# A change to a kernel

A Trainium2 kernel in raw Bass. Each change is traced through the code before it is run; then its result is given, and at the end why.

## The inputs

From the reference program:

~~~python
D_MODEL = 1024
BATCH = 1
SEQ = 256
DEPTH = 2
D_SSD = D_MODEL
SSD_HEADDIM = 64
SSD_HEADS = D_SSD // SSD_HEADDIM
SSD_GROUPS = 4
HEADS_PER_GROUP = SSD_HEADS // SSD_GROUPS
SSD_STATE = 128
CHUNK = 128
CONV_WIDTH = 3
CONV_XBC = D_SSD + 2 * SSD_GROUPS * SSD_STATE
D_SC = D_MODEL
SC_GROUPS = 16
D_MIX = D_SSD + D_SC
D_FF = ((8 * D_MODEL // 3 + 255) // 256) * 256
RMS_EPS = 1e-5
DT_MIN = 1e-3
DT_MAX = 1e-1
IN_COLS = D_SSD + CONV_XBC + 2 * SSD_HEADS + 3 * D_SC
SPLIT_POINTS = (D_SSD,
                D_SSD + CONV_XBC,
                D_SSD + CONV_XBC + SSD_HEADS,
                D_SSD + CONV_XBC + 2 * SSD_HEADS,
                D_SSD + CONV_XBC + 2 * SSD_HEADS + D_SC,
                D_SSD + CONV_XBC + 2 * SSD_HEADS + 2 * D_SC)
_first_inputs = first_inputs
_narrow_inputs = first_inputs
CONV_CH = D_MODEL // 2
CONV_WIDTH_2 = 31
DIFF_QK_DIM = 64
DIFF_V_DIM = 2 * DIFF_QK_DIM
DIFF_HEADS = D_MODEL // 256
MOBA_HEAD_DIM = 64
MOBA_TOPK = 3
def setup_inputs(seed=0):
    out = dict(first_inputs(seed))
    for name, value in second_inputs(seed + 1).items():
        if name != "x":
            out[name + "_2"] = value
    return out
def setup_inputs(seed=0):
    import zlib
    import numpy as np
    out = dict(_drawn_inputs(seed))
    spreads = {}
    factors = {'b_gate_2': 8.0,
     'conv_b_2': 8.0,
     'conv_ln_g_2': 199.419,
     'conv_ln_b_2': 200.0,
     'lam_q1_2': 6.345,
     'lam_k1_2': 8.0,
     'lam_q2_2': 7.489,
     'lam_k2_2': 200.0,
     'diff_subln_g_2': 200.0,
     'b_ff1_2': 7.892,
     'b_ff2_2': 2.874}
    for name, (base, spread) in spreads.items():
        noise = np.random.default_rng([zlib.crc32(name.encode()), seed]).standard_normal(out[name].shape)
        drawn = base * np.exp(spread * noise) if base else spread * noise
        out[name] = __import__('jax').numpy.asarray(drawn.astype(out[name].dtype))
    for name, factor in factors.items():
        out[name] = (out[name] * factor).astype(out[name].dtype)
    return out
~~~

## The kernel

This version passes the check below. Parts that the changes do not touch are left out, as marked.

~~~python
import math
from contextlib import ExitStack
import numpy as np
import concourse.bass as bass
from concourse import mybir
SEQ = 256
D = 1024
P = 128
DEPTH = 2
TOK = SEQ // P
EPS = 1e-5
HEADS = 16
# ... lines 13 to 28 left out
RAW = 3
SPL = 2
RING = 4
P1 = {}
_at = 0
for _name, _n in (("xbc_w", 48), ("xbc_b", 16), ("norm1", 8), ("norm2", 8), ("ssd_norm", 8), ("sc_w", 24),
                  ("dt_bias", 1), ("a_exp", 1), ("ffn_w", 132), ("ffn_b", 44), ("d_skip", 8)):
    P1[_name] = _at
# ... lines 37 to 80 left out
class Chain:
    def __init__(self, engine, sem):
        self.engine, self.sem, self.n = engine, sem, 0
    def __call__(self, instruction):
        instruction.then_inc(self.sem, 1)
        self.n += 1
        return self.n
    def sync(self, n=None):
        if self.n:
            self.engine.wait_ge(self.sem, self.n if n is None else n)
    def restart(self):
        self.sync()
        self.engine.sem_clear(self.sem)
        self.n = 0
def chunks_first(a):
# ... lines 96 to 100 left out
    out.insert(DT_CHUNK, ("dt", w_in, 0, 8, COL_DT, 128))
# ... lines 102 to 146 left out
P1_LATE = P1["ffn_w"]
# ... lines 148 to 151 left out
DT_CHUNK = 1
# ... lines 153 to 160 left out
def build(nc, a, consts, out):
# ... lines 162 to 164 left out
    with ExitStack() as ctx:
# ... lines 166 to 168 left out
            return ctx.enter_context(nc.semaphore(name))
        raw = sb("raw_weights", [P, RAW, 2048])
        whi = sb("weights_hi", [P, SPL, 2048], f32r)
        wlo = sb("weights_lo", [P, SPL, 2048], f32r)
        nh = sb("input_hi", [P, 8, SEQ], f32r)
        nl = sb("input_lo", [P, 8, SEQ], f32r)
        hidh = sb("hidden_hi", [P, 16, SEQ], f32r)
        hidl = sb("hidden_lo", [P, 16, SEQ], f32r)
        h = sb("residual", [P, TOK, D])
        sqb = sb("squares", [P, 8, SEQ])
        n_tok = sqb[:].rearrange("p a t -> p (a t)").rearrange("p (t d) -> p t d", t=TOK)
        kc = sb("constants", [P, NKC])
        pall1 = sb("params_first", [P, DEPTH, NP1])
        pall2 = sb("params_second", [P, DEPTH, NP2])
        pc1 = sb("params_first_layer", [P, NP1])
        pc2 = sb("params_second_layer", [P, NP2])
        in_cols = sb("input_norm_columns", [P, DEPTH, 2, 8])
        in_col = sb("input_norm_layer", [P, 2, 8])
        stats = sb("norm_statistics", [P, TOK, 2, 6])
        norm_small = sb("norm_small", [P, 6, TOK])
        skips = sb("skips", [P, DEPTH, HEADS])
        mean_var = sb("norm_mean_var", [P, TOK, 2])
# ... lines 191 to 197 stand in the diff
        with ExitStack() as c0:
            prow = sb("param_rows", [P, 16, P], c=c0)
            prow2 = sb("param_rows_second", [P, 4, P], c=c0)
            lamv = sb("lambda_vectors", [P, 4, DEPTH, 64], c=c0)
        with ExitStack() as c1:
            xdt = sb("x_times_dt", [P, 2, TOK, D], c=c1)
            xbc = sb("xbc", [P, XBC_TILES, SEQ], c=c1)
            zz = sb("z_gate", [P, 8, SEQ], c=c1)
            scores = sb("masked_scores", [P, GROUPS, 768], c=c1)
            decay = sb("decay", [P, 2, 768], c=c1)
            dtok = sb("dt_and_a_tokens", [P, 4, 32], c=c1)
        with ExitStack() as c2:
            gates = sb("gates", [P, 24, SEQ], c=c2)
            qk = sb("queries_keys", [P, 16, SEQ], c=c2)
            vtok = sb("values_tokens", [P, TOK, D], c=c2)
            hpad = sb("conv_padded", [P, 4, SEQ + TAPS - 1], c=c2)
            cacc = sb("conv_sums", [P, 4, SEQ], c=c2)
        cs_tok = diag[:, 2, :].rearrange("p (k e) -> p k e", k=4)
        fcol = diag[:, 3, 0:32].rearrange("p (i k) -> p i k", i=2)
        yb = diag[:, 4:8, :].rearrange("p (m a) b -> p m (a b)", m=2)
        ln1_rows, ff2_row = qk[:, 8:16, :].rearrange("p a t -> p (a t)").rearrange("p (s d) -> p s d", d=D), vtok[:, 0, :]
        scale_rows = gates[:].rearrange("p a t -> p (a t)").rearrange("p (s d) -> p s d", d=D)
        dts = sqb[0:32, 0:5, :]
        dta = sqb[0:32, 5:7, :]
# ... lines 222 to 235 left out
        rows2_zero, lam_exp, rstd_ready, var_ready, root_ready, half_ready, n_first = sem("rows2_zero"), sem("lam_exp"), sem("rstd_ready"), sem("var_ready"), sem("root_ready"), sem("minus_half_ready"), sem("first_tokens_scaled")
# ... lines 237 to 248 left out
        dt_dve, dt_act, dta_ready = sem("dt_dve"), sem("dt_act"), sem("dta_ready")
# ... lines 250 to 269 left out
        pool_chain, pool_added = sem("pool_chain"), sem("pool_added")
# ... lines 271 to 277 left out
        def p1(name, i=0):
            return pc1[:, P1[name] + i:P1[name] + i + 1]
# ... lines 280 to 302 left out
        def _(sp):
            def scale_row(dst, src, done):
                sp.dma_start(dst, src.to_broadcast([P, D])).then_inc(done, 16)
# ... lines 306 to 331 left out
            for l in range(DEPTH):
                cx = l * C1
                for c, (_, view, k0, nk, col, n) in enumerate(list1):
# ... lines 335 to 338 left out
                    if l == 0 and c == RAW - 1:
                        sp.wait_ge(zero_ready, 1)
                        fetch(nc.sync, skips[:], a["d_skip"].unsqueeze(0).to_broadcast([P, DEPTH, HEADS]), skip_loaded)
# ... lines 342 to 347 left out
                if l == DEPTH - 1:
# ... lines 349 to 355 left out
                    for i, name in enumerate(("lam_q1_2", "lam_k1_2", "lam_q2_2", "lam_k2_2")):
                        fetch(nc.sync, lamv[:, i], a[name].unsqueeze(0).to_broadcast([P, DEPTH, 64]), lam_loaded)
# ... lines 358 to 401 left out
        def _(pe):
# ... lines 403 to 508 left out
            for l in range(DEPTH):
# ... lines 510 to 551 left out
                def rows(p):
                    if p == 0:
                        pe.wait_ge(sc_ready, l * 4 + 2)
                    for d in range(2):
                        t = slice(d * SEQ, (d + 1) * SEQ)
                        for i in range(2):
                            e, r = 16 * d + 2 * p + i, slice(64 * i, 64 * i + 64)
                            last = mm(acc[i][:, t], one_hot[r, e:e + 1].to_broadcast([64, P]), sums[r, t], start=True, stop=True)
# ... lines 560 to 596 left out
                for c in range(1, 25):
                    if c == DT_CHUNK:
# ... lines 599 to 602 left out
                    if c == 5:
                        pe.wait_ge(dta_ready, l + 1)
                        pe.sem_inc(waited, 1)
                        for i in range(2):
                            for t in range(TOK):
                                k = 2 * i + t
                                last = nc.tensor.transpose(acc[0][:, k * 32:(k + 1) * 32], dta[:, i, t * P:(t + 1) * P],
# ... lines 610 to 780 left out
                for q in range(4):
                    half = q % 2
                    pe.wait_ge(ring_free, ux + (U2_WO + 2 * half + 2))
                    pe.wait_ge(mp_split, l * 4 + 2 + 2 * (q // 2))
                    gemm_out(36 + q, cx, ring[2 * half:2 * half + 2], 4 * (q // 2), q < 2, q >= 2, out_mid if q >= 2 else None)
                keep_clock(12, acc[3])
                turned(l * 2 + (2 * DEPTH + 1))
                u = U2_FF
                gemm_paced(C2_FF, cx, u, ux, ring[u % RING], l * 16 + (16 * DEPTH + 8))
                for j in range((FF2_PAIRS - 1) // 3):
                    for i in range(3):
                        c, x = C2_FF + 1 + 2 * i, cx + j * 6
                        v = U2_FF + 1 + i
                        pe.wait_ge(ring_free, ux + j * 3 + (v + 2))
                        gemm(c, x, None, ux, [ring[1 + i]], 8, 256, nh, nl)
                        pe.wait_ge(hid_ready, l * FF2_PAIRS + j * 3 + (DEPTH * FF_PAIRS + i + 1))
                        down(c + 1, x, 8 + 2 * i, i == 0 and j == 0).then_inc(chunk_done, 1)
                pe.wait_ge(hid_ready, l * FF2_PAIRS + (DEPTH * FF_PAIRS + FF2_PAIRS))
                down_last(C2 - 1, cx, 8)
                keep_clock(14, ring[3])
        @block.gpsimd
        def _(pool):
# ... lines 803 to 808 stand in the diff
                    pool.wait_ge(var_ready, r * 2 + t + 1)
                    nc.gpsimd.tensor_tensor(norm_small[:, 3, t:t + 1], norm_small[:, 2, t:t + 1], minus_half[:, 0:1], ALU.pow).then_inc(root_ready, 1)
# ... lines 811 to 817 stand in the diff
            pool.wait_ge(zero_ready, 3)
            for i in range(2):
                rows = slice(64 * i, 64 * i + 64)
# ... lines 821 to 827 stand in the diff
                    roots(k // 2 - 1)
                    roots(k // 2)
# ... lines 830 to 835 stand in the diff
            roots(2 * DEPTH - 1)
            pool.wait_ge(lam_loaded, 16 * 4)
            chain(nc.gpsimd.tensor_tensor(lamv[:, 0:4:2], lamv[:, 0:4:2], lamv[:, 1:4:2], ALU.mult))
            chain.sync()
            for n in (32, 16, 8, 4, 2):
                chain(nc.gpsimd.tensor_tensor(lamv[:, 0:4:2, :, 0:n], lamv[:, 0:4:2, :, 0:n], lamv[:, 0:4:2, :, n:2 * n], ALU.add))
                chain.sync()
            nc.gpsimd.tensor_tensor(small[:, 8:8 + 2 * DEPTH].rearrange("p (l i) -> p i l", i=2), lamv[:, 0:4:2, :, 0], lamv[:, 0:4:2, :, 1], ALU.add).then_inc(lam_done, 1)
            roots(2 * DEPTH)
            pool.wait_ge(lam_exp, 1)
            e = small[:, 0:2 * DEPTH].rearrange("p (l i) -> p l i", i=2)
            lam, subln = pall2[:, :, P2["lam"]], pall2[:, :, P2["subln"]]
            chain(nc.gpsimd.tensor_tensor(lam, e[:, :, 0], e[:, :, 1], ALU.subtract))
            chain(nc.gpsimd.tensor_tensor(subln, subln, K("one_less_lambda", 2), ALU.mult))
            chain.sync()
            nc.gpsimd.tensor_tensor(lam, lam, K("lambda_init", 2), ALU.add).then_inc(p_ready, 1)
            chain.restart()
            for l in range(DEPTH):
                spread_roots(4 * DEPTH + 2 * l, 8)
                spread_roots(4 * DEPTH + 2 * l + 1, TOK)
                for m in range(4):
                    pool.wait_ge(ring_free, l * U2 + (UB2 + U2_OUT + 4 + m + RING + 1))
                    x = macc[:, 2 * m:2 * m + 2, :]
                    nc.gpsimd.tensor_tensor(x, x, tmp[m % 2][:], ALU.add).then_inc(pool_added, 1)
# ... lines 860 to 864 left out
            chain(nc.gpsimd.tensor_tensor(x, unit(n_tok, 0, 0), scale_rows[:, 0, 0:512], ALU.mult))
            chain.sync()
            nc.gpsimd.tensor_tensor(x, x, scale_rows[:, 1, 0:512], ALU.add).then_inc(out_by_pool, 1)
        @block.scalar
        def _(act):
            chain = Chain(act, act_chain)
            A = nc.scalar.activation
            def split_hi(c, cx, cr, n=1024):
                s, t = c % RAW, c % SPL
                act.wait_ge(raw_loaded[s], cr * 16 + 16 * (c // RAW + 1))
                act.wait_ge(chunk_done, cx + (c + 1))
                for i in range(2):
                    A(whi[:, t, i * n:(i + 1) * n], raw[:, s, i * n:(i + 1) * n], ACT.Copy).then_inc(hi_done, 1)
# ... lines 878 to 896 left out
            split_hi(0, 0, 0)
            act.wait_ge(p_ready, 4)
            a_exp = pall1[0:32, :, P1["a_exp"]]
            chain(A(a_exp, a_exp, ACT.Exp))
# ... lines 901 to 919 left out
            for l in range(DEPTH):
                cx, cr, ux = l * C1, l * (C1 // RAW), l * U1
                A(pc1[:, 0:P1_LATE], pall1[:, ds(l, 1), 0:P1_LATE].rearrange("p a n -> p (a n)"), ACT.Copy).then_inc(pc_ready, 1)
                act.wait_ge(pc_ready, l * 2 + 1)
                input_hi(l * 2, "norm1")
                split_hi(1, cx, cr, columns(list1, 1))
# ... lines 926 to 934 left out
                A(pc1[:, P1_LATE:NP1], pall1[:, ds(l, 1), P1_LATE:NP1].rearrange("p a n -> p (a n)"), ACT.Copy).then_inc(pc_ready, 1)
# ... lines 936 to 957 left out
                def extras(c):
                    if c == 5:
                        act.wait_ge(dtT, l + 1)
                        A(dtok[:].rearrange("p a b -> p (a b)"), acc[0][:, 0:128], ACT.Copy)
                        a_tok = acc[0][:, 64:128].rearrange("p (t e) -> p t e", t=TOK)
                        A(a_rep, a_tok.unsqueeze(2).to_broadcast([P, TOK, 4, 32]), ACT.Copy).then_inc(dtok_ready, 1)
                        act.wait_ge(const_loaded, 16)
                        act.sem_inc(waited, 1)
                        A(one_hot[:], K("one_hot", 32), ACT.Copy)
                    if c == 6:
                        act.wait_ge(cs_done, l + 1)
                        A(sums, acc[2][:, :], ACT.Copy).then_inc(sums_hi_ready, 1)
                        A(diag[:, 2, :], acc[3][:, 0:128], ACT.Copy).then_inc(cs_ready, 1)
                    if c - 2 in GROUP_END:
                        group_hi(GROUP_END[c - 2])
                    if c in ROW_SLOTS:
                        p = ROW_SLOTS.index(c)
                        drops(p, 0)
                        heads_exp(p, 0)
                        drops(p, 1)
                    if c in GROUP_END:
                        group_squares(GROUP_END[c])
                for c in range(9):
                    multiplied(c, cx)
# ... lines 982 to 988 stand in the diff
                    q = c - (c > DT_CHUNK)
                    if c in (0, 8):
                        split_hi(c + 2, cx, cr)
                    for m in range(2):
# ... lines 993 to 1000 stand in the diff
                for q in range(4):
                    c = 9 + q
                    u = 8 + q
                    multiplied(c, cx)
                    if q:
                        act.wait_ge(ring_free, ux + (u + RING))
                    else:
                        act.wait_ge(xbc_ready, l * 8 + 8)
                    A(tmp[4][:], pair(ring[u % RING]), ACT.Tanh, scale=0.5).then_inc(th_ready, 1)
                    late(c)
                    split_hi(c + 2, cx, cr)
                    extras(c)
                for j in range(4):
                    c, u = 13 + 3 * j, 12 + 3 * j
                    multiplied(c, cx)
                    A(tmp[0][:], pair(ring[u % RING]), ACT.Copy).then_inc(sc_mid, 1)
                    late(c)
                    split_hi(c + 2, cx, cr)
                    extras(c)
                    late(c + 1)
                    split_hi(c + 3, cx, cr)
# ... lines 1022 to 1028 left out
                    split_hi(c + 4, cx, cr)
# ... lines 1030 to 1032 left out
                for c in range(25, 33):
                    late(c)
                    if c < 32:
                        split_hi(c + 2, cx, cr)
# ... lines 1037 to 1043 left out
                split_hi(34, cx, cr)
                act.wait_ge(pc_ready, l * 2 + 2)
                ffn_cols = pc1[:, P1["ffn_w"]:P1["ffn_w"] + 176].rearrange("p (a h t) -> p a h t", a=4, h=2)
                def ffn_pair(c, x, xr, u, y, gs, gx):
# ... lines 1048 to 1050 left out
                    for side in range(2):
# ... lines 1052 to 1057 left out
                        split_hi(c + side + 2, x, xr)
# ... lines 1059 to 1064 left out
                ffn_pair(C1_FFN, cx, cr, U1_FFN, ux, 0, 0)
                for j in range((FF_PAIRS - 1) // 2):
                    for i in range(2):
                        x, xr, y = cx + j * 6, cr + j * 2, ux + j * 4
                        c = C1_FFN + 2 + 3 * i
                        ffn_pair(c, x, xr, U1_FFN + 2 + 2 * i, y, 1 + i, j * 2)
                        split_hi(c + 4, x, xr)
# ... lines 1072 to 1088 left out
            A(small[:, 0:2 * DEPTH], small[:, 8:8 + 2 * DEPTH], ACT.Exp).then_inc(lam_exp, 1)
            for l in range(DEPTH):
                cx, cr, ux = l * C2 + CB2, l * (C2 // RAW) + CB2 // RAW, l * U2 + UB2
# ... lines 1092 to 1094 left out
                split_hi(1, cx, cr)
# ... lines 1096 to 1099 left out
                def exps(p):
                    for r in range(2):
                        act.wait_ge(smax, l * 16 + 2 * p + r + 1)
                        e = probs[r] if p < 4 else block_probs(2 * p - 4 + r)
                        for t, (lo, hi) in enumerate(spans):
                            k = 2 * r + t
                            last = A(e[:, lo:hi], e[:, lo:hi], ACT.Exp, bias=small[:, k:k + 1], scale=-1.0, accum_out=small[:, 8 + k:9 + k])
                        last.then_inc(e_done, 1)
                def scaled(m):
                    act.wait_ge(block_scales, l * 4 + m + 1)
                    for r in range(2):
                        e = block_probs(4 + 2 * m + r)
                        for t, (lo, hi) in enumerate(spans):
                            last = A(e[:, lo:hi], e[:, lo:hi], ACT.Copy, scale=small[:, 12 + 2 * r + t:13 + 2 * r + t])
# ... lines 1114 to 1152 left out
                for c in range(28):
# ... lines 1154 to 1174 left out
                    split_hi(c + 2, cx, cr)
# ... lines 1176 to 1180 left out
                split_hi(30, cx, cr)
                split_hi(31, cx, cr)
# ... lines 1183 to 1192 left out
                split_hi(32, cx, cr, columns(list2, 32))
                split_hi(33, cx, cr, columns(list2, 33))
                for q in range(4):
                    if q < 3:
                        split_hi(34 + q, cx, cr, columns(list2, 34 + q))
                    act.wait_ge(mp_ready, l * 4 + q + 1)
                    A(hidh[:, 2 * q:2 * q + 2, :], macc[:, 2 * q:2 * q + 2, :], ACT.Copy, scale=0.5).then_inc(mp_hi, 1)
                split_hi(37, cx, cr)
                for c in range(36, 39):
                    split_hi(c + 2, cx, cr)
                scale_first(l * 2 + (2 * DEPTH + 1))
                shifted_hi(l * 2 + (2 * DEPTH + 1), lambda k: p2("ln1_g", k), lambda k: p2("ln1_b", k))
                split_hi(41, cx, cr)
                def ff_pair(c, x, xr, u, y, gs, gx):
                    split_hi(c + 2, x, xr)
# ... lines 1208 to 1210 left out
                ff_pair(C2_FF, cx, cr, U2_FF, ux, 0, 0)
                for j in range((FF2_PAIRS - 1) // 3):
                    for i in range(3):
                        x, xr, y = cx + j * 6, cr + j * 2, ux + j * 3
                        c = C2_FF + 1 + 2 * i
                        ff_pair(c, x, xr, U2_FF + 1 + i, y, 1 + i, j * 3)
                        split_hi(c + 3, x, xr)
# ... lines 1218 to 1220 left out
        def _(dve):
            V = nc.vector
            chain = Chain(dve, dve_chain)
            stt, ts, tt = V.scalar_tensor_tensor, V.tensor_scalar, V.tensor_tensor
            MUL, ADD, SUB = ALU.mult, ALU.add, ALU.subtract
            def split_lo(c, cx, halves=(0, 1), n=1024):
                s, t = c % RAW, c % SPL
                for i in halves:
                    dve.wait_ge(hi_done, cx * 2 + (2 * c + i + 1))
                    r = slice(i * n, (i + 1) * n)
                    tt(wlo[:, t, r], raw[:, s, r], whi[:, t, r].bitcast(f32), SUB).then_inc(w_ready, 1)
# ... lines 1232 to 1237 left out
            def both(x):
                return x.unsqueeze(1).to_broadcast([P, 2, SEQ])
            def rsqrt_diagonals(k, sums, n, scale, signal):
                y = small[:, 24:24 + n]
                ts(small[:, 16:16 + n], sums, scale, EPS, MUL, ADD).then_inc(spread_var, 1)
                dve.wait_ge(spread_root, k + 1)
                for i in range(n):
                    last = ts(diag[:, i, :], ident, y[:, i:i + 1], None, MUL)
                last.then_inc(signal, 1)
            def root(r, t, centred):
                v, y = norm_small[:, 2, t:t + 1], norm_small[:, 3, t:t + 1]
                if centred:
                    chain.sync()
                    n = chain(V.bn_aggr(mean_var[:, t, :], stats[:, t, :, :]))
                    yield
                    chain.sync(n)
                    ts(v, mean_var[:, t, 1:2], EPS, None, ADD).then_inc(var_ready, 1)
                else:
                    n = chain(ts(v, norm_small[:, 0, t:t + 1], 1.0 / D, EPS, MUL, ADD))
                    yield
                    chain.sync(n)
                    stt(out=v, in0=norm_small[:, 1, t:t + 1], scalar=1.0 / D, in1=v, op0=MUL, op1=ADD).then_inc(var_ready, 1)
                yield
                if t == 0 and centred:
                    dve.wait_ge(root_ready, r * 2 + 1)
                    stt(out=norm_small[:, 5, 0:1], in0=mean_var[:, 0, 0:1], scalar=-1.0, in1=y, op0=MUL, op1=MUL).then_inc(rstd_ready, 1)
                    yield
            def steps(first, n):
                for _ in range(n):
                    next(first, None)
            def second_tokens(r, first, centred, half_summed=None, summed=None):
# ... lines 1269 to 1271 left out
                if not centred:
                    dve.wait_ge(root_ready, r * 2 + 1)
                    for half_ in range(2):
                        ts(unit(n_tok, 0, half_), unit(h, 0, half_), norm_small[:, 3, 0:1], None, MUL).then_inc(n_first, 1)
                    dve.wait_ge(ss_ready, half_summed)
                    next(second)
# ... lines 1278 to 1281 left out
                for lo, hi in ((0, 256), (256, 512), (512, 1024)):
                    o, x, y = n_tok[:, 1, lo:hi], h[:, 1, lo:hi], norm_small[:, 3, 1:2]
                    if centred:
                        ins = ts(o, x, mean_var[:, 1, 0:1], y, SUB, MUL)
                    else:
                        ins = ts(o, x, y, None, MUL)
                    ins.then_inc(n_scaled, 1)
            def input_lo(r, weight):
                for i, k in enumerate(TRANSPOSED):
                    if r == 0 and i == 4:
                        split_lo(0, 0, halves=(1,))
                    dve.wait_ge(n_hi, r * 8 + (i + 1))
                    stt(out=nl[:, k, :], in0=half(acc[k // 2], k % 2), scalar=p1(weight, k), in1=nh[:, k, :].bitcast(f32),
                        op0=MUL, op1=SUB).then_inc(n_ready, 1)
            def shifted_lo(r, gain, bias):
                def y(i):
                    return tmp[i // 2 % 2][:, i % 2, :]
                def low(i):
                    k = TRANSPOSED[i]
                    dve.wait_ge(n_hi, r * 8 + (i + 1))
                    tt(nl[:, k, :], y(i), nh[:, k, :].bitcast(f32), SUB).then_inc(n_ready, 1)
                for i in range(0, 8, 2):
# ... lines 1304 to 1307 left out
                    ts(y(i), half(acc[k // 2], k % 2), gain(k), bias(k), MUL, ADD).then_inc(n_fp, 1)
# ... lines 1309 to 1313 left out
            def bn(t, half_):
                chain(V.bn_stats(stats[:, t, half_, :], unit(h, t, half_)))
# ... lines 1316 to 1318 left out
            for half_ in range(2):
                x = unit(h, 0, half_)
                V.tensor_tensor_reduce(out=unit(n_tok, 0, half_), in0=x, in1=x, scale=1.0, scalar=0.0, op0=MUL, op1=ADD,
# ... lines 1322 to 1325 left out
            dve.wait_ge(x_loaded[1], 16)
            second_tokens(0, first, False, 1, 2)
            dve.wait_ge(pt_ready, 1)
            for l in range(DEPTH):
                ts(pall1[:, l, 0:64], ring[0][:, l * P:l * P + 64], 0.5, None, MUL).then_inc(p_ready, 1)
                V.tensor_copy(pall1[:, l, 64:P1_LATE], ring[0][:, l * P + 64:l * P + P1_LATE]).then_inc(p_ready, 1)
            split_lo(0, 0, halves=(0,))
            chain.restart()
            for l in range(DEPTH):
                cx, ux = l * C1, l * U1
                dve.wait_ge(pc_ready, l * 2 + 1)
                input_lo(l * 2, "norm1")
                split_lo(1, cx, n=columns(list1, 1))
                def outer_taps(dst, b, w, read):
                    for m in range(2):
                        chain(stt(out=dst(m)[:, 1:SEQ], in0=b(m)[:, 0:SEQ - 1], scalar=w(0, m), in1=dst(m)[:, 1:SEQ], op0=MUL, op1=ADD))
                    for m in range(2):
                        chain.sync(chain.n if m else chain.n - 1)
                        last = stt(out=dst(m)[:, 0:SEQ - 1], in0=b(m)[:, 1:SEQ], scalar=w(2, m), in1=dst(m)[:, 0:SEQ - 1], op0=MUL, op1=ADD)
                        if m == 0:
                            chain(last)
                    if read is None:
# ... lines 1348 to 1378 stand in the diff
                    dve.wait_ge(sc_ready, l * 4 + h // 4 + 1)
                    tt(decay[:, i, :], decay[:, i, :], scores[:, h // 4, :], MUL).then_inc(v_ready, 1)
                def mask_scores(g):
                    dve.wait_ge(sc_done, l * 4 + g + 1)
                    b, m = acc[g][:, :], scores[:, g, :]
                    chain(tt(wide(m), b.rearrange("p (a b) -> p a b", b=256), K("upper", 512).rearrange("p (a b) -> p a b", b=256), MUL))
                    tt(m[:, 256:512].rearrange("p (a b) -> p a b", b=P), corners(b),
                       K("lower", 256).rearrange("p (a b) -> p a b", b=P), MUL).then_inc(sc_ready, 1)
                def group_gate(g):
                    if g == 0:
                        dve.wait_ge(pc_ready, l * 2 + 2)
                    dve.wait_ge(y_done, l * 8 + 2 * g + 2)
                    for m in range(2):
                        k = 2 * g + m
                        chain(stt(out=yb[:, m, :], in0=xbc[:, k, :], scalar=p1("d_skip", k), in1=half(acc[2 + g % 2], m), op0=MUL, op1=ADD))
                    chain.sync()
                    stt(out=yb, in0=yb, scalar=0.5, in1=zz[:, 2 * g:2 * g + 2, :], op0=MUL, op1=MUL).then_inc(y2_ready, 1)
                def group_rsqrt(g):
                    dve.wait_ge(gstat, l * 4 + g + 1)
                    rsqrt_diagonals(l * 4 + g, acc[2 + g % 2][:, 0:TOK], TOK, 1.0 / 256, gdiag)
                def group_scale(g):
                    dve.wait_ge(gbc, l * 4 + g + 1)
                    for m in range(2):
                        k = 2 * g + m
                        last = stt(out=yb[:, m, :], in0=yb[:, m, :], scalar=p1("ssd_norm", k), in1=acc[2 + g % 2][:, 0:SEQ], op0=MUL, op1=MUL)
# ... lines 1404 to 1406 left out
                def group_lo(g):
                    dve.wait_ge(y_hi, l * 4 + g + 1)
                    tt(hidl[:, 2 * g:2 * g + 2, :], yb, hidh[:, 2 * g:2 * g + 2, :].bitcast(f32), SUB).then_inc(mixssd_ready, 1)
# ... lines 1410 to 1413 left out
                def extras(c):
                    if c == 6:
                        dve.wait_ge(sums_hi_ready, l + 1)
                        for i in range(2):
                            r = slice(64 * i + 32, 64 * i + 64)
                            tt(sums[r, :], acc[2][r, :], sums[r, :].bitcast(f32), SUB).then_inc(sums_lo_ready, 1)
                    if c in (7, 8):
                        t = c - 7
                        for q in range(2):
                            dve.wait_ge(xT_done, l * 4 + 2 * t + q + 1)
                            b = acc[2 * t + q][:, :].rearrange("p (h d) -> p h d", d=64)
                            for d in range(2):
                                col = dtok[:, t, 16 * d + 8 * q:16 * d + 8 * q + 8].unsqueeze(2).to_broadcast([P, 8, 64])
                                tt(xdt[:, d, t, 512 * q:512 * q + 512].rearrange("p (h d) -> p h d", d=64), b, col, MUL).then_inc(xdt_ready, 1)
                    if c in (9, 10):
                        for g in range(2 * (c - 9), 2 * (c - 8)):
                            mask_scores(g)
                    if c - 2 in GROUP_END:
                        group_scale(GROUP_END[c - 2])
                    if c - 2 in GROUP_END:
                        group_lo(GROUP_END[c - 2])
                    if c in GROUP_END:
                        if GROUP_END[c]:
                            dve.wait_ge(mixssd_ready, l * 4 + GROUP_END[c])
# ... lines 1438 to 1454 stand in the diff
                        split_lo(c + 2, cx)
# ... lines 1456 to 1469 stand in the diff
                    extras(c)
                for q in range(4):
                    c = 9 + q
                    u = 8 + q
                    multiplied(c, cx)
                    dve.wait_ge(th_ready, l * 23 + u + 1)
                    stt(out=zz[:, 2 * q:2 * q + 2, :], in0=tmp[4][:], scalar=1.0, in1=pair(ring[u % RING]), op0=ADD, op1=MUL).then_inc(ring_free, 1)
                    late(c)
                    split_lo(c + 2, cx)
                    extras(c)
                for j in range(4):
                    c, u = 13 + 3 * j, 12 + 3 * j
                    dve.wait_ge(sc_mid, l * 8 + 2 * j + 1)
                    dve.sem_inc(ring_free, 1)
                    late(c)
                    split_lo(c + 2, cx)
                    extras(c)
                    multiplied(c + 1, cx)
                    tt(tmp[1][:], tmp[0][:], pair(ring[(u + 1) % RING]), MUL).then_inc(ring_free, 1)
                    late(c + 1)
                    split_lo(c + 3, cx)
                    dve.wait_ge(sc_mid, l * 8 + 2 * j + 2)
# ... lines 1492 to 1497 left out
                    tt(tmp[3][:], tmp[2][:], pair(ring[(u + 2) % RING]), MUL).then_inc(pb_ready, 1)
# ... lines 1499 to 1501 left out
                    split_lo(c + 4, cx)
                    dve.wait_ge(mixsc_hi, l * 4 + j + 1)
                    tt(hidl[:, 8 + 2 * j:10 + 2 * j, :], tmp[3][:], hidh[:, 8 + 2 * j:10 + 2 * j, :].bitcast(f32), SUB).then_inc(mixsc_ready, 1)
                    extras(c + 2)
                for c in range(25, 33):
                    if c >= 31:
                        half_ = c - 31
                        for t in range(TOK):
# ... lines 1510 to 1514 left out
                            tt(x, x, ring[2 * half_ + t][:, :], ADD).then_inc(ring_free, 1)
# ... lines 1516 to 1520 left out
                    if c < 32:
                        split_lo(c + 2, cx)
# ... lines 1523 to 1525 left out
                split_lo(34, cx)
                def ffn_pair(c, x, u, y, gs, gx, closes=False):
                    f = fcol[:, gs % 2, :]
                    for side in range(2):
# ... lines 1530 to 1533 left out
                        if side == 0:
                            split_lo(c + 2, x)
                            dve.wait_ge(th_ready, l * 23 + gx + (gs + 13))
                            chain(stt(out=tmp[0][:], in0=tmp[4][:], scalar=1.0, in1=tmp[0][:], op0=ADD, op1=MUL))
                    chain.sync()
                    dve.wait_ge(ring_free, y + (u + RING + 2))
                    stt(out=tmp[1][:], in0=tmp[0][:], scalar=0.5, in1=tmp[1][:], op0=MUL, op1=MUL).then_inc(prod_ready, 1)
                    split_lo(c + 3, x, halves=(0,) if closes else (0, 1))
                    dve.wait_ge(hid_hi, l * FF_PAIRS + gx + (gs + 1))
                    t0 = 2 * (gs % 2)
                    tt(hidl[:, t0:t0 + 2, :], tmp[1][:], hidh[:, t0:t0 + 2, :].bitcast(f32), SUB).then_inc(hid_ready, 1)
                    if closes:
                        split_lo(c + 3, x, halves=(1,))
                ffn_pair(C1_FFN, cx, U1_FFN, ux, 0, 0)
                chain.restart()
                for j in range((FF_PAIRS - 1) // 2):
                    for i in range(2):
# ... lines 1551 to 1553 left out
                        split_lo(c + 4, x)
                    chain.restart()
                for q in range(4):
# ... lines 1557 to 1565 left out
                    tt(x, x, acc[2 * half_ + t][:, :], ADD).then_inc(h_added, 1)
# ... lines 1567 to 1570 left out
            for l in range(DEPTH):
# ... lines 1572 to 1574 left out
                split_lo(1, cx)
# ... lines 1576 to 1578 left out
                def residual(t, half_):
                    x, cols = unit(h, t, half_), slice(512 * half_, 512 * half_ + 512)
                    n = chain(stt(out=x, in0=unit(n_tok, t, half_), scalar=ALPHA, in1=scale_rows[:, 0, cols], op0=MUL, op1=MUL))
                    chain.sync(n)
                    chain(stt(out=x, in0=scale_rows[:, 1, cols], scalar=ALPHA, in1=x, op0=MUL, op1=ADD))
                def taps():
                    last = [0] * CONV_TILES
                    for i in range(TAPS):
                        for k in range(CONV_TILES):
                            src, w = hpad[:, k, i:i + SEQ], p2("conv_w", 4 * i + k)
                            if i == 0:
                                dve.wait_ge(h_conv, l * 2 + 1 + k // 2)
                                last[k] = chain(ts(cacc[:, k, :], src, w, p2("conv_b", k), MUL, ADD))
                            else:
                                chain.sync(last[k])
                                ins = stt(out=cacc[:, k, :], in0=src, scalar=w, in1=cacc[:, k, :], op0=MUL, op1=ADD)
# ... lines 1595 to 1598 left out
                            yield
                tap = taps()
                def masked(p):
# ... lines 1602 to 1606 left out
                    for r in range(2):
# ... lines 1608 to 1610 left out
                        for t, (lo, hi) in enumerate(spans):
                            mask = K("mask_causal", hi - lo, 256 - (hi - lo))
                            last = V.tensor_tensor_reduce(out=e[:, lo:hi], in0=acc[r][:, lo:hi], in1=mask, scale=-SCALE,
                                                          scalar=3e38, op0=ADD, op1=ALU.min, accum_out=small[:, 2 * r + t:2 * r + t + 1])
                        last.then_inc(smax, 1)
                def diff_mix(i):
                    dve.wait_ge(e_done, l * 16 + 2 * i + 2)
                    r = small[:, 12:16]
                    chain(V.reciprocal(r, small[:, 8:12]))
                    chain.sync()
                    chain(ts(r[:, 2:4], r[:, 2:4], p2("lam"), None, MUL))
                    chain.sync()
                    for t, (lo, hi) in enumerate(spans):
                        chain(ts(probs[1][:, lo:hi], probs[1][:, lo:hi], r[:, 2 + t:3 + t], None, MUL))
# ... lines 1625 to 1627 left out
                    for t, (lo, hi) in enumerate(spans):
                        last = stt(out=mixed[:, lo:hi], in0=probs[0][:, lo:hi], scalar=r[:, t:t + 1], in1=probs[1][:, lo:hi], op0=MUL, op1=SUB)
# ... lines 1630 to 1632 left out
                def block_recip(m):
                    dve.wait_ge(e_done, l * 16 + 10 + 2 * m)
                    V.reciprocal(small[:, 12:16], small[:, 8:12]).then_inc(block_scales, 1)
                def extras(c):
# ... lines 1637 to 1649 left out
                    if 2 <= m < 5 and not late or m == 4 and late:
                        k = m - 2 + late
                        dve.wait_ge(m_hi, l * 4 + k + 1)
                        tt(hidl[:, 4 + k, :], acc[3][:, 0:SEQ], hidh[:, 4 + k, :].bitcast(f32), SUB).then_inc(moba_ready, 1)
                    if 0 <= c - FIRST_SCORES - 3 < 4:
                        h = c - FIRST_SCORES - 3
                        dve.wait_ge(pv_done, l * 12 + h + 1)
                        V.tensor_copy(ob[h // 2][:, h % 2, :], acc[3][:, 0:SEQ]).then_inc(ob_ready, 1)
# ... lines 1658 to 1660 left out
                    if c == 27:
                        dve.wait_ge(cmean, l + 1)
                        for q in range(2):
                            x = cacc[:, 2 * q:2 * q + 2, :]
                            tt(x, x, both(acc[0][:, 0:SEQ]), SUB).then_inc(cc_ready, 1)
                    if c == 25:
                        dve.wait_ge(obc, l + 1)
                        for q in range(2):
                            for i in range(2):
                                last = stt(out=ob[q][:, i, :], in0=ob[q][:, i, :], scalar=p2("subln"), in1=half(acc[q], i), op0=MUL, op1=MUL)
# ... lines 1671 to 1673 left out
                        for q in range(2):
                            dve.wait_ge(o_hi, l * 2 + q + 1)
                            tt(hidl[:, 2 * q:2 * q + 2, :], ob[q][:], hidh[:, 2 * q:2 * q + 2, :].bitcast(f32), SUB).then_inc(diff_ready, 1)
                    for _ in range(TAPS * CONV_TILES if c == 26 else CONV_OPS.get(c, 0)):
                        next(tap, None)
                for c in range(28):
                    kind, b = list2[c][0], ring[c % RING]
                    dve.wait_ge(act_read, l * 28 + c + 1)
                    if kind == "qk":
                        i = c - 4 if c < 8 else c - 6
                        tt(qk[:, 2 * i:2 * i + 2, :], pair(b), both(K("cos", SEQ)), MUL).then_inc(ring_free, 1)
                    else:
                        dve.sem_inc(ring_free, 1)
                    if kind == "conv_g":
                        j = c // 2
                        stt(out=hpad[:, 2 * j:2 * j + 2, TAPS - 1:], in0=tmp[3][:], scalar=1.0, in1=tmp[2][:], op0=ADD, op1=MUL).then_inc(h_conv, 1)
                    split_lo(c + 2, cx)
                    if c < 4:
                        residual(c // 2, c % 2)
                    if 5 <= c <= 8 or 11 <= c <= 14:
# ... lines 1694 to 1698 left out
                        chain(tt(y, y, both(K("sin", SEQ)), MUL))
                        chain.sync()
                        x = qk[:, 2 * i:2 * i + 2, :]
                        tt(x, x, y, ADD).then_inc(qk_ready, 1)
                    extras(c)
                def gated(c):
                    j, first = (c - 28, True) if c < 30 else (c - 30, False)
                    multiplied(c, cx)
                    for m in range(2):
# ... lines 1708 to 1711 left out
                        stt(out=o, in0=g, scalar=1.0, in1=pair(ring[u % RING]), op0=ADD, op1=MUL).then_inc(ring_free, 1)
                    split_lo(c + 2, cx, n=columns(list2, c + 2))
# ... lines 1714 to 1718 left out
                for q in range(2):
                    for m in range(2):
                        k = 2 * q + m
                        last = stt(out=cacc[:, k, :], in0=cacc[:, k, :], scalar=p2("ln_g", k), in1=acc[1][:, 0:SEQ], op0=MUL, op1=MUL)
# ... lines 1723 to 1725 left out
                for q in range(2):
                    x = cacc[:, 2 * q:2 * q + 2, :]
                    dve.wait_ge(cth, l * 2 + q + 1)
                    stt(out=x, in0=tmp[3 + q][:], scalar=1.0, in1=x, op0=ADD, op1=MUL).then_inc(cact, 1)
                for q in range(2):
                    dve.wait_ge(chi, l * 2 + q + 1)
                    t = slice(8 + 2 * q, 10 + 2 * q)
                    tt(hidl[:, t, :], cacc[:, 2 * q:2 * q + 2, :], hidh[:, t, :].bitcast(f32), SUB).then_inc(conv_ready, 1)
# ... lines 1734 to 1737 left out
                for q in range(4):
# ... lines 1739 to 1741 left out
                    stt(out=tmp[q % 2][:], in0=gates[:, 2 * q:2 * q + 2, :], scalar=1.0, in1=pair(ring[u % RING]), op0=ADD, op1=MUL).then_inc(ring_free, 1)
                    dve.wait_ge(ring_free, ux + (u + RING + 1))
                    tt(x, x, tmp[q % 2][:], ADD).then_inc(mp_ready, 1)
                    if q < 3:
                        split_lo(c + 2, cx, n=columns(list2, c + 2))
                    dve.wait_ge(mp_hi, l * 4 + q + 1)
                    stt(out=hidl[:, 2 * q:2 * q + 2, :], in0=x, scalar=0.5, in1=hidh[:, 2 * q:2 * q + 2, :].bitcast(f32), op0=MUL, op1=SUB).then_inc(mp_split, 1)
                split_lo(37, cx)
                for c in range(36, 40):
                    if c >= 38:
                        half_ = c - 38
                        for t in range(TOK):
# ... lines 1754 to 1758 left out
                            tt(x, x, ring[2 * half_ + t][:, :], ADD).then_inc(ring_free, 1)
# ... lines 1760 to 1764 left out
                    if c == 36:
                        dve.wait_ge(ln1_rows_loaded, l * 48 + 48)
                        dve.sem_inc(waited, 1)
                        chain(stt(out=ln1_rows[:, 1, :], in0=ln1_rows[:, 1, :], scalar=ALPHA, in1=ff2_row, op0=MUL, op1=ADD))
                    if c < 39:
                        split_lo(c + 2, cx)
                second_tokens(l * 2 + (2 * DEPTH + 1), first, True)
                shifted_lo(l * 2 + (2 * DEPTH + 1), lambda k: p2("ln1_g", k), lambda k: p2("ln1_b", k))
                split_lo(41, cx)
                def ff_pair(c, x, u, y, gs, gx, hx):
                    multiplied(c, x)
                    for m in range(2):
# ... lines 1777 to 1779 left out
                        last = ts(tmp[gs % 3][:, m, :], half(b, m), bias, 0.0, ADD, ALU.max)
# ... lines 1781 to 1783 left out
                    split_lo(c + 2, x)
                    dve.wait_ge(ring_free, y + (u + RING + 1))
                    chain(tt(tmp[3][:], tmp[gs % 3][:], tmp[gs % 3][:], MUL))
# ... lines 1787 to 1789 left out
                    tt(hidl[:, t0:t0 + 2, :], tmp[3][:], hidh[:, t0:t0 + 2, :].bitcast(f32), SUB).then_inc(hid_ready, 1)
# ... lines 1791 to 1793 left out
                for j in range((FF2_PAIRS - 1) // 3):
                    dve.wait_ge(hid_ready, hx + j * 3 + 1)
                    cols = ds(j * RES_STEP, RES_COLS)
                    n = chain(stt(out=tmp[4][:, :, 0:RES_COLS], in0=n_tok[:, :, cols], scalar=ALPHA,
                                  in1=ln1_rows[:, 0:1, cols].to_broadcast([P, TOK, RES_COLS]), op0=MUL, op1=MUL))
                    chain.sync(n)
                    chain(tt(h[:, :, cols], tmp[4][:, :, 0:RES_COLS], ln1_rows[:, 1:2, cols].to_broadcast([P, TOK, RES_COLS]), ADD))
                    for i in range(3):
# ... lines 1802 to 1804 left out
                        split_lo(c + 3, x)
                    chain.restart()
                for q in range(4):
# ... lines 1808 to 1815 left out
                    tt(x, x, acc[2 * half_ + t][:, :], ADD).then_inc(h_added, 1)
# ... lines 1817 to 1823 left out
            for t, half_ in ((0, 1), (1, 0), (1, 1)):
                x, r = unit(h, t, half_), slice(512 * half_, 512 * half_ + 512)
                n = chain(tt(x, unit(n_tok, t, half_), scale_rows[:, 0, r], MUL))
                chain.sync(n)
                tt(x, x, scale_rows[:, 1, r], ADD).then_inc(out_ready, 1)
# ... lines 1829 to 1844 left out
~~~

## The check

Each version is built for the chip and then run in the instruction-level simulator with its race detector on. The run must end, and the outputs must be finite and agree with the reference within bounds. A version can fail by a data race, a semaphore race, a deadlock, NaN or inf, wrong values, a read of memory that it has not written, or a refusal by the build. The simulator fills memory that was never written with NaN and refuses most reads of bytes that still belong to an earlier tile. The race detector takes semaphore waits and drains, with what follows from them, as order. Queue order serves between TensorE's matmuls and transposes, except in the row-tile case below; on another engine it does not order a compute instruction's write after an earlier compute instruction's read, whatever the distance. It also counts as data races, when nothing orders them, two engines on one PSUM bank and 32-partition quadrant, reads included; two matmuls from different row tiles of one tiling mode into one bank and quadrant; and two Pool instructions in which different Q7 cores both read or both write the same 16 partitions, the cores being counted from each operand's start partition. A wait on an engine's compute instruction covers its earlier compute instructions. Most reads of SBUF or PSUM bytes last written under another tensor's name are refused, padding included.

## Change 1, to the kernel above

~~~diff
--- before.py
+++ after.py
@@ -191,7 +191,7 @@
         zt = sb("zeros", [P, 512], bf16)
         tmp = [sb(f"pair{i}", [P, 2, SEQ]) for i in range(5)]
         small = sb("small", [P, 64])
-        minus_half = small[:, 56:64]
+        minus_half, minus_one = small[:, 56:64], small[0:32, 55:56]
         spread_var, spread_root = ctx.enter_context(nc.semaphore("spread_var")), ctx.enter_context(nc.semaphore("spread_root"))
         one_hot = sb("one_hot", [P, 32], f32r)
         diag = sb("diagonals", [P, 8, P])
@@ -803,6 +803,7 @@
             pool.memset(prow[:, 0:6, :], 0.0).then_inc(zero_ready, 1)
             pool.memset(zt[:], 0.0).then_inc(zero_ready, 1)
             pool.memset(minus_half, -0.5).then_inc(half_ready, 1)
+            pool.memset(minus_one, -1.0).then_inc(half_ready, 1)
             pool.memset(in_cols[:], 0.0).then_inc(zero_ready, 1)
             def roots(r):
                 for t in range(TOK):
@@ -811,7 +812,28 @@
             def spread_roots(k, n):
                 pool.wait_ge(spread_var, k + 1)
                 nc.gpsimd.tensor_tensor(small[:, 24:24 + n], small[:, 16:16 + n], minus_half[:, 0:n], ALU.pow).then_inc(spread_root, 1)
-            pool.wait_ge(half_ready, 1)
+            def soft_plus(l):
+                x, u, w, ln, one, den, a = [dts[:, i, :] for i in range(5)] + [dta[:, i, :] for i in range(2)]
+                pool.wait_ge(dt_dve, l * 2 + 2)
+                chain(nc.gpsimd.tensor_scalar(one, w, 1.0, None, ALU.is_equal))
+                chain(nc.gpsimd.tensor_scalar(den, w, -1.0, None, ALU.add))
+                chain(nc.gpsimd.tensor_scalar(x, x, 0.0, None, ALU.max))
+                chain.sync()
+                chain(nc.gpsimd.tensor_tensor(den, den, one, ALU.add))
+                chain.sync()
+                chain(nc.gpsimd.tensor_tensor(den, den, minus_one.to_broadcast([32, SEQ]), ALU.pow))
+                pool.wait_ge(dt_act, l * 2 + 2)
+                chain(nc.gpsimd.tensor_tensor(one, one, ln, ALU.add))
+                chain.sync()
+                chain(nc.gpsimd.tensor_tensor(den, den, u, ALU.mult))
+                chain.sync()
+                chain(nc.gpsimd.tensor_tensor(den, den, one, ALU.mult))
+                chain.sync()
+                chain(nc.gpsimd.tensor_tensor(den, den, x, ALU.add))
+                chain.sync()
+                nc.gpsimd.tensor_scalar(a, den, pc1[0:32, P1["a_exp"]:P1["a_exp"] + 1], -1.0, ALU.mult, ALU.mult).then_inc(dta_ready, 1)
+            chain = Chain(pool, pool_chain)
+            pool.wait_ge(half_ready, 2)
             roots(0)
             pool.wait_ge(root_ready, TOK)
             pool.wait_ge(skip_loaded, 16)
@@ -821,7 +843,6 @@
                 if i:
                     pool.wait_ge(skip_ready, 1)
                 nc.gpsimd.tensor_copy(pall1[rows, :, P1["d_skip"]:P1["d_skip"] + 8], skips[rows, :, i:HEADS:2]).then_inc(skip_ready, 1)
-            chain = Chain(pool, pool_chain)
             pool.wait_ge(skip_ready, 2)
             for k in range(4 * DEPTH):
                 if k and k % 4 == 0:
@@ -830,6 +851,8 @@
                 if k == 4 * DEPTH - 1:
                     pool.wait_ge(y_done, HEADS // 2 * DEPTH)
                     pool.memset(prow2[:], 0.0).then_inc(rows2_zero, 1)
+                if k % 4 == 0:
+                    soft_plus(k // 4)
                 spread_roots(k, TOK)
             pool.memset(hpad[:, :, 0:TAPS - 1], 0.0).then_inc(zero_ready, 1)
             pool.memset(scale_rows[:, 1, :], 0.0).then_inc(zero_ready, 1)
@@ -982,7 +1005,6 @@
                     if c == DT_CHUNK:
                         act.wait_ge(dt_dve, l * 2 + 1)
                         A(dts[:, 1, :], dts[:, 1, :], ACT.Exp).then_inc(dt_act, 1)
-                        split_hi(c + 2, cx, cr)
                         act.wait_ge(dt_dve, l * 2 + 2)
                         A(dts[:, 3, :], dts[:, 2, :], ACT.Ln).then_inc(dt_act, 1)
                         continue
@@ -993,8 +1015,8 @@
                         k = 2 * q + m
                         last = A(xbc[:, k, :], half(ring[q % RING], m), ACT.Identity, bias=p1("xbc_b", k), scale=p1("xbc_w", 16 + k))
                     last.then_inc(conv_mid, 1)
-                    if 0 < c < 8:
-                        split_hi(c + 2, cx, cr)
+                    if c < 8:
+                        split_hi(c + 2 if c else 3, cx, cr)
                     act.wait_ge(ring_free, ux + (q + RING + 1))
                     A(tmp[4][:], xbc[:, 2 * q:2 * q + 2, :], ACT.Tanh).then_inc(th_ready, 1)
                     extras(c)
@@ -1348,31 +1370,7 @@
                         chain(last)
                     else:
                         last.then_inc(read, 1)
-                x, w, u_, ln = dts[:, 0, :], dts[:, 2, :], dts[:, 1, :], dts[:, 3, :]
-                def steps_of_dt():
-                    one, den = dts[:, 4, :], dta[:, 0, :]
-                    dve.wait_ge(dt_dve, l * 2 + 2)
-                    chain(ts(one, w, 1.0, None, ALU.is_equal))
-                    yield
-                    chain.sync()
-                    chain(stt(out=den, in0=w, scalar=-1.0, in1=one, op0=ADD, op1=ADD))
-                    yield
-                    chain.sync()
-                    chain(V.reciprocal(den, den))
-                    dve.wait_ge(dt_act, l * 2 + 2)
-                    chain(tt(one, one, ln, ADD))
-                    yield
-                    chain.sync()
-                    chain(tt(den, den, one, MUL))
-                    yield
-                    chain.sync()
-                    chain(tt(den, den, u_, MUL))
-                    yield
-                    chain.sync()
-                    chain(stt(out=den, in0=x, scalar=0.0, in1=den, op0=ALU.max, op1=ADD))
-                    yield
-                    chain.sync()
-                    ts(dta[:, 1, :], den, pc1[0:32, P1["a_exp"]:P1["a_exp"] + 1], -1.0, MUL, MUL).then_inc(dta_ready, 1)
+                x, w, u_ = dts[:, 0, :], dts[:, 2, :], dts[:, 1, :]
                 def heads_decayed(p, i):
                     h = 2 * p + i
                     dve.wait_ge(exp_ready, l * 16 + h + 1)
@@ -1438,17 +1436,14 @@
                         group_gate(GROUP_END[c])
                     if c - 1 in GROUP_END:
                         group_rsqrt(GROUP_END[c - 1])
-                dt_steps = steps_of_dt()
                 for c in range(9):
                     multiplied(c, cx)
                     if c == DT_CHUNK:
                         chain(ts(x, acc[0][0:32, 0:SEQ], pc1[0:32, P1["dt_bias"]:P1["dt_bias"] + 1], None, ADD))
                         chain.sync()
                         stt(out=u_, in0=x, scalar=-1.0, in1=x, op0=MUL, op1=ALU.min).then_inc(dt_dve, 1)
-                        split_lo(c + 2, cx, halves=(0,))
                         dve.wait_ge(dt_act, l * 2 + 1)
                         ts(w, u_, 1.0, None, ADD).then_inc(dt_dve, 1)
-                        split_lo(c + 2, cx, halves=(1,))
                         continue
                     q = c - (c > DT_CHUNK)
                     if c in (0, 8):
@@ -1456,14 +1451,8 @@
                     dve.wait_ge(conv_mid, l * 30 + q + 1)
                     outer_taps(lambda m: xbc[:, 2 * q + m, :], lambda m: half(ring[q % RING], m),
                                lambda tap, m: p1("xbc_w", 16 * tap + 2 * q + m), ring_free)
-                    if c > DT_CHUNK:
-                        next(dt_steps, None)
-                        next(dt_steps, None)
-                    if 0 < c < 8:
-                        split_lo(c + 2, cx)
-                    if c > DT_CHUNK:
-                        next(dt_steps, None)
-                        next(dt_steps, None)
+                    if c < 8:
+                        split_lo(c + 2 if c else 3, cx)
                     dve.wait_ge(th_ready, l * 23 + q + 1)
                     y = xbc[:, 2 * q:2 * q + 2, :]
                     stt(out=y, in0=tmp[4][:], scalar=1.0, in1=y, op0=ADD, op1=MUL).then_inc(xbc_ready, 1)
~~~

### Trace

**Step 1. Hunks in order.**
- 191: names `minus_one = small[0:32, 55:56]`, an SBUF view of `small`.
- 803: adds a Pool memset of it, with a second `half_ready` increment.
- 811: adds Pool `soft_plus(l)` over `dts` (five rows of `sqb`) and `dta` (rows 5 and 6). It touches `dt_dve`, `dt_act`, `pool_chain`, `dta_ready`. `chain` is created earlier and the wait becomes `half_ready` 2.
- 821: drops the old place of `chain`.
- 830: calls `soft_plus(k // 4)` at k = 0 and 4.
- 982, 993: ScalarE's `split_hi(3)` moves from c = 1 to c = 0.
- 1348: removes the VectorE generator `steps_of_dt` and shortens the name list.
- 1438, 1456: removes the steps and moves `split_lo(3)` to c = 0.

**Step 2. `minus_one`.** Does another writer touch column 55 of `small`? Printed uses are columns 0 to 19, 16 to 23, 24 to 31, and 56 to 63. The memset starts at partition 0 and covers 32, and the reader `minus_one.to_broadcast([32, SEQ])` also starts at partition 0. Pool increments `half_ready` for `minus_half`, then for `minus_one`, and waits for 2 before `roots(0)`, so both values are in place. Uses of `small` in left-out lines are not visible.

**Step 3. Arithmetic.** The unpacking gives seven names: rows 0 to 4 of `dts` are x, u, w, ln, one; `dta` rows are den and a. VectorE writes x to row 0, u to row 1, w to row 2, and ScalarE writes `dts[:, 3, :]` with Ln. The names match.
Old result: max(x,0) + u·(one+ln)/(w−1+one). New: den = w−1, then +one, then power −1, then ·u, ·(one+ln), +max(x,0). Row a is −den·a_exp in both.
At w = 1, den is 0 + 1 = 1 and the factor is 1 + 0, giving u. Otherwise w−1 lies between about 1.2e-7 and 1, so the power has a positive base and stays finite. The values agree up to rounding.

**Step 4. Order inside `soft_plus`.** With layer 0 counts: one (1), den (2), x (3), sync at 3. den+one is 4, sync at 4. The power is 5, and one+ln is 6. Does 6 overwrite `one` while instruction 4 still reads it? The sync at 4 precedes it. Sync at 6 precedes den·u (7), sync, den·one (8), sync, den+x (9), sync, then a. Every in-place chain on den is therefore waited for. All operands start at partition 0 and span 32, so the same two Q7 cores serve each one. The Trainium skill warns that consecutive Pool instructions are no barrier between cores; each dependent pair here has a semaphore wait in any case.

**Step 5. Inputs from other engines.** Pool waits `dt_dve` 2l+2, set by VectorE's `ts(w, u_, ...)`. That covers the earlier `stt(out=u_, in0=x, ...)`, so writing max(x,0) into x meets no outstanding VectorE read. ScalarE's Exp into u ended before VectorE's w, through `dt_act` 2l+1. Ln only reads w, beside Pool's reads of w. ln is read after `dt_act` 2l+2. `pc1` a_exp is written by ScalarE under `pc_ready` 2l+1, for which VectorE waited before `input_lo`; Pool inherits that through `dt_dve`. The offset precedes `ffn_w`, so it is in the early copy.

**Step 6. `sqb` is also `n_tok`.** Could Pool write `dts[:, 4]` or `dta` while TensorE still transposes `n_tok`? VectorE's `multiplied(1)` precedes dt_dve; its body is left out, but it must follow the chunk 1 matmuls whose PSUM VectorE reads, and these follow the transposes in TensorE's in-order stream. Afterwards, `dta` is read by TensorE after `dta_ready` l+1, which stands on Pool's last instruction. den was synced before it. ScalarE then waits `dtT` l+1 and increments `dtok_ready`; in extras(6) it increments `sums_hi_ready`, for which VectorE waits at c = 6. Later writes of `n_tok`, and of x, w and `pc1` in layer 1, lie behind that chain. This also replaces the removed VectorE wait for Ln, since Pool waits for it before `dta_ready`.

**Step 7. PSUM bank `acc[0]`.** At c = 5 TensorE writes `acc[0][:, k*32:...]`, while VectorE read `acc[0][0:32, 0:SEQ]` at c = 1. `dta_ready` used to come from VectorE itself. Now it comes from Pool, which waited on a later VectorE instruction, so the bank read is still behind it.

**Step 8. Moved splits.** ScalarE before: c=0 split 2, c=1 split 3, c=2 split 4. Now: c=0 splits 2 and then 3, c=1 none, c=2 split 4, c=7 split 9, c=8 split 10. VectorE: c=0 splits 2 and 3, c=1 none, c=2 split 4, c=8 split 10. Both go through the chunks once, in order, so `hi_done` and `w_ready` numbering holds.
Can `split_hi(3)` at c = 0 stall for ever? It waits `chunk_done` cx+4. Since `split_hi(0)` waits for 1 before any chunk has run, there is a start offset in unseen lines; with two slots, 4 means chunk 1 finished. Chunk 1 needs split 1 on both engines, which stands before the c loop, and writes `acc[0]`, freed in `input_lo`. It needs nothing from ScalarE after this wait as far as printed; lines 599 to 602 are left out.
`raw` slot 0 for chunk 3 needs chunk 0's splits, which are done. VectorE at c = 0 waits `conv_mid`, which ScalarE increments before `split_hi(3)`; `outer_taps` then frees the ring, which ScalarE needs for Tanh after the split; VectorE's `split_lo(3)` waits only for `hi_done`. The circle does not close.

**Step 9. Pool's place in the queue.** At k = 0 Pool has waited for `roots(0)`, the skip load (issued by SP at c = 2 of layer 0) and `skip_ready`. None needs `dta_ready`: TensorE's c = 5 is later than the third weight fetch. At k = 4 Pool first does `spread_roots(3)`, `roots(1)` and `roots(2)`, all in layer 0 or the start of layer 1, before the dt chunk of layer 1. At k = 7 the older `y_done` wait applies. For `dt_dve` 2l+2, VectorE waits `dt_act` 2l+1, and ScalarE waits `dt_dve` 2l+1: this ends.

**Step 10. Legality and removed syncs.** All operands are SBUF f32, so the Trainium skill's ban on Pool in PSUM is not met. Pool already ran tensor_tensor with `ALU.pow`; tensor_scalar with is_equal, max, or a `[32,1]` pointer beside an immediate is new on Pool, and the Trainium skill does not say it is refused. On VectorE, did a removed `chain.sync` protect other work? `outer_taps` syncs on its own counts, and the final `stt` into y waits `th_ready`, which follows `ring_free` from the last tap. No such use remains. `ln` has no other printed user in that block.

**Step 11. Weighing.** No fault was found. The riskiest new access is Pool's in-place max on x and its writes into `sqb`, closed by `pool.wait_ge(dt_dve, l * 2 + 2)` at entry and by `dta_ready` on the last instruction at exit. Remaining doubt is Pool's acceptance of the tensor_scalar forms, and unseen users of `small` column 55. The forecast is a pass.

Verdict before the run: it passes the check (chance of passing: 83 in 100).

### Result

The version passed the check. It also gave the right result on a Trainium2 chip.

## Why change 1 passed

A near version failed with a data race:

~~~text
RaceCondition: Single-core race (core 0)
READ(squares) without proper synchronization with prior op WRITE(squares) which is Pool instruction #19, but this READ is only synchronized with Pool instructions through #18.
Prior Instruction I-14248 :  PL TensorTensor wait:S[pool_chain]>=4 out=[dt.float32@squares_set+1280:[[2048, 32], [1, 256]]] in=[dt.float32@squares_set+1280:[[2048, 32], [1, 256]], dt.float32@small_set+55:[[64, 32], [0, 256]]] op=AluOpType.pow  update:S[pool_chain]++1
[cut]
~~~

From that version to this one:

~~~diff
--- before.py
+++ after.py
@@ -825,4 +825,5 @@
                 pool.wait_ge(dt_act, l * 2 + 2)
                 chain(nc.gpsimd.tensor_tensor(one, one, ln, ALU.add))
+                chain.sync()
                 chain(nc.gpsimd.tensor_tensor(den, den, u, ALU.mult))
                 chain.sync()
~~~

The likeliest place to break is the power step. It writes `den` in place, `one + ln` follows without touching `den`, then `den * u` reads `den`. Counting `chain` in layer 0: `one` 1, `den` 2, `x` 3, `den + one` 4, power 5, `one + ln` 6. The printed `chain.sync()` after `one + ln` waits for 6. A wait on an engine's compute instruction covers its earlier compute instructions, so it orders the power as well.

The near version lacks only that line. Its message names `PL TensorTensor wait:S[pool_chain]>=4` with `op=AluOpType.pow`, writing `squares_set+1280`; 1280 is 5 times 256, row 5 of `sqb`, which is `dta[:, 0, :]`, so `den`. The reader is cut from the message; likely it is `den * u`, since `one + ln` never reads `den`. The read was ordered only through #18, and the power is #19.

The deciding rule comes from the message: Pool issue order alone does not order the read after the write. The Trainium skill states a hazard only where a different core wrote the partitions; here one start and 32 partitions give the same cores, and no chip run of the near version is shown. In the previous kernel the generator's `chain.sync()` calls on VectorE ordered the reciprocal before the multiplies.

The trace in hindsight. The forecast was right. Step 4 decided it: its count puts the power at 5, and "Sync at 6 precedes den·u (7)" is the line that the near version lacks; the message's `>=4` confirms the count.

Step 2 has one false range: "columns 0 to 19". The printed lambda and softmax uses are 0 to 3 and 8 to 15; column 55 stays clear of them.

Step 8 rested on a guessed start offset of `chunk_done` and left-out lines 599 to 602, step 6 on the unseen body of `multiplied`. The pass settles both for the simulator, along with Pool's acceptance of the `tensor_scalar` forms and users of column 55; the right chip result is a separate run.

To carry over. When an in-place chain is moved to Pool, check that a covering semaphore wait or an explicit drain stands between each write of the buffer and its next read, even where an unrelated instruction sits between them.
